# A change to a kernel

A Trainium2 kernel in Tile. Each change is traced through the code before it is run; then its result is given, and at the end why.

## The inputs

From the reference program:

~~~python
D_MODEL = 4096
BATCH = 1
SEQ = 256
DEPTH = 1
MIX_WIDTH = 2 * D_MODEL
D_SSM = MIX_WIDTH // 2
SSM_HEADDIM = 64
SSM_HEADS = D_SSM // SSM_HEADDIM
SSM_GROUPS = 8
SSM_HEADS_PER_GROUP = SSM_HEADS // SSM_GROUPS
SSM_STATE = 128
SSM_CHUNK = 128
D_XBC = D_SSM + 2 * SSM_GROUPS * SSM_STATE
D_LRU = MIX_WIDTH - D_SSM
LRU_BLOCK = 256
LRU_HEADS = D_LRU // LRU_BLOCK
LRU_C = 8.0
CONV_WIDTH = 4
NORM_EPS = 1e-5
DEEPNORM_ALPHA = (2.0 * DEPTH) ** 0.25
DEEPNORM_BETA = (8.0 * DEPTH) ** -0.25
SPLIT_SIZES = (D_SSM, D_XBC, SSM_HEADS, D_LRU, D_LRU)
SPLIT_POINTS = tuple(int(v) for v in np.cumsum(SPLIT_SIZES)[:-1])
D_IN_PROJ = sum(SPLIT_SIZES)
kernel_name = "hymba_style_ssd_rglru_deepnorm"
_first_inputs = setup_inputs
_narrow_inputs = setup_inputs
~~~

The reference program's inputs, by name, type and shape:

~~~text
x: float32 [1, 256, 4096]
w_in: float32 [1, 4096, 18496]
ssd_conv_w: float32 [1, 4, 6144]
ssd_conv_b: float32 [1, 6144]
ssd_dt_bias: float32 [1, 64]
ssd_a_log: float32 [1, 64]
ssd_d: float32 [1, 64]
ssd_norm_w: float32 [1, 4096]
lru_conv_w: float32 [1, 4, 4096]
lru_conv_b: float32 [1, 4096]
lru_wa: float32 [1, 16, 256, 256]
lru_ba: float32 [1, 16, 256]
lru_wx: float32 [1, 16, 256, 256]
lru_bx: float32 [1, 16, 256]
lru_lambda: float32 [1, 4096]
w_out: float32 [1, 8192, 4096]
ln_g: float32 [1, 4096]
ln_b: float32 [1, 4096]
~~~

## The kernel

This version passes the check below. Parts that the changes do not touch are left out, as marked.

~~~python
import contextlib
import math
import concourse.bass as bass
import concourse.tile as tile
from concourse import mybir
F32 = mybir.dt.float32
F32R = mybir.dt.float32r
I32 = mybir.dt.int32
AF = mybir.ActivationFunctionType
ALU = mybir.AluOpType
P = 128
D = 4096
S = 256
KT = D // P
NP = KT // 2
SP = (2, 4, 6, 8, 10, 12)
EPS = 1e-5
ALPHA = 2.0 ** 0.25
LAG = 3
ON_POOL = ((2, 4, 6), (1, 3))
Z0, X0, B0, C0, DT0, LX0, LG0 = 0, 4096, 8192, 9216, 10240, 10304, 14400
LCW, LCB, LBA, LBX, LLAM, SCW, SCB, SNW, MSK, NPK = 0, 128, 160, 192, 224, 256, 448, 496, 528, 534
def body(tc, xT, x, wl, ws, wz, wd, wc, wq, wg, pk, hv, ln_g, ln_b, out):
    nc = tc.nc
    act, dve, pe, pool, dma = nc.scalar, nc.vector, nc.tensor, nc.gpsimd, nc.sync.dma_start
    stack = contextlib.ExitStack()
    with stack:
        ent = stack.enter_context
        con = ent(tc.tile_pool(name="con", bufs=1))
        ap = ent(tc.tile_pool(name="ap", bufs=1))
        wp = ent(tc.tile_pool(name="wp", bufs=1))
        wk_cm = tc.tile_pool(name="wk", bufs=1)
        wk = wk_cm.__enter__()
        ps = ent(tc.tile_pool(name="ps", bufs=1, space=bass.MemoryType.PSUM))
        dram = ent(tc.tile_pool(name="dram", bufs=1, space=bass.MemoryType.DRAM))
        def bank(i, shape=(P, 512), name="acc"):
            return ps.tile(list(shape), F32, name=name, tag=f"b{i}", bufs=1)
        class Small:
            banks, n = (1, 2, 3, 7), 0
            def tile(self, shape, dtype=F32, name="mp"):
                self.n += 1
                return bank(self.banks[self.n % len(self.banks)], shape, name)
        mp = Small()
        pkt = con.tile([P, NPK], F32, name="pkt")
        hvt = con.tile([P, 3, 64], F32, name="hvt")
        ident = con.tile([P, P], F32, name="ident")
        mler = con.tile([P, P], F32R, name="mler")
        mgtr = con.tile([P, P], F32R, name="mgtr")
        mle = mler.bitcast(F32)
        mhalf = con.tile([P, 2], F32, name="mhalf")
        c8 = con.tile([P, 32], F32, name="c8")
        nc8 = con.tile([P, 32], F32, name="nc8")
        dt = con.tile([P, 2, 64], F32, name="dt")
        adh = con.tile([P, 2, 64], F32R, name="adh")
        adl = con.tile([P, 2, 64], F32R, name="adl")
        dec = con.tile([P, 64], F32, name="dec")
        ea = con.tile([P, 64], F32, name="ea")
        na = con.tile([P, 64], F32, name="na")
        def load_consts():
            dma(pkt, pk)
            for i in range(3):
                dma(hvt[:, i, :], hv[i].partition_broadcast(P))
        def make_masks():
            pool.memset(ident, 0.0)
# ... lines 65 to 72 left out
            pool.affine_select(out=mgt, in_=mgt, compare_op=ALU.is_gt, fill=0.0, base=0,
                               pattern=[[-1, P]], channel_multiplier=1)
            act.copy(mler, mle0)
            act.copy(mgtr, mgt)
        def exp_small(dst, src, n):
            xc, k, r = t2k("ex", [P, n]), t2k("ek", [P, n]), t2k("er", [P, n])
            bits = t2k("eb", [P, n], I32)
            dve.tensor_scalar(xc, src, -87.0, 89.0, op0=ALU.max, op1=ALU.min)
            dve.tensor_scalar(k, xc, math.log2(math.e), 1.5 * 2.0 ** 23, op0=ALU.mult, op1=ALU.add)
            dve.tensor_scalar(k, k, 1.5 * 2.0 ** 23, None, op0=ALU.subtract)
            dve.scalar_tensor_tensor(out=r, in0=k, scalar=-0.693359375, in1=xc, op0=ALU.mult, op1=ALU.add)
            dve.scalar_tensor_tensor(out=r, in0=k, scalar=2.12194440054690583e-4, in1=r, op0=ALU.mult, op1=ALU.add)
# ... lines 85 to 93 left out
        def softplus(dst, src, n, scale):
            def t(nm):
                return t2k(nm, [P, n])
            ax, e, z, z2, q = t("ax"), t("e"), t("z"), t("z2"), t("q")
            dve.scalar_tensor_tensor(out=ax, in0=src, scalar=-1.0, in1=src, op0=ALU.mult, op1=ALU.min)
            yield from exp_small(e, ax, n)
            dve.tensor_scalar(z2, e, 2.0, None, op0=ALU.add)
            dve.reciprocal(z, z2)
# ... lines 102 to 114 left out
        def pump():
            if 1 in state.values():
                return
            for single in (True, False):
                for q in heads:
                    if q[0] == single and not (single and hold[0]):
                        heads.remove(q)
                        state[q[1]] = 1
                        pend.append(q[2](q[1], q[3]))
                        return
        def tick():
            pump()
            for g in list(pend):
                if g not in pend:
                    continue
                try:
                    next(g)
                except StopIteration:
                    pend.remove(g)
        def flush(g):
            if g in pend:
                for _ in g:
                    pass
                pend.remove(g)
        def start(g):
            pend.append(g)
            return g
        def rawtile(shape=(P, 4, 512), name="raw"):
            return wp.tile(list(shape), F32, name=name, tag="raw", bufs=3)
        def hitile(shape=(P, 4, 512)):
            return wp.tile(list(shape), F32R, name="hi", tag="hi", bufs=3)
        def lotile(shape=(P, 4, 512)):
            return wp.tile(list(shape), F32R, name="lo", tag="lo", bufs=3)
        def rest(lo, raw, hi):
            dve.tensor_tensor(out=lo, in0=raw, in1=hi.bitcast(F32), op=ALU.subtract)
        def add(out, i0, i1):
            dve.tensor_tensor(out=out, in0=i0, in1=i1, op=ALU.add)
        def split(raw):
            hi, lo = hitile(raw.shape), lotile(raw.shape)
            act.copy(hi, raw)
            rest(lo, raw, hi)
            return hi, lo
        A = [None] * NP
        def newpair(p):
            A[p] = ap.tile([P, 8 if p in SP else 4, 2, P], F32R, name="A", tag=f"A{p}", bufs=1)
        def split_a(p, s0, raw):
            n = raw.shape[1]
            act.copy(A[p][:, s0:s0 + n, 0, :], raw)
            dve.tensor_tensor(out=A[p][:, s0:s0 + n, 1, :], in0=raw, in1=A[p][:, s0:s0 + n, 0, :].bitcast(F32),
                              op=ALU.subtract)
        def mtile(shape, dtype=F32, name="ma"):
            return wk.tile(shape, dtype, name=name, tag=tags[1], bufs=tags[2])
        def load_pair(src):
            xr = mtile([P, 4, P])
            pool.dma_start(out=xr.rearrange("p a s -> p (a s)"), in_=src)
            return xr
        def build(p, xr):
            newpair(p)
            split_a(p, 0, xr)
        def combos(p, xr):
            t = t2k("sc", [P, 4, P])
            a11, a21, a12, a22 = (xr[:, i, :] for i in range(4))
            for o, i0, i1, op in ((0, a21, a22, ALU.add), (1, t[:, 0, :], a11, ALU.subtract),
                                  (2, a21, a11, ALU.subtract), (3, a12, t[:, 1, :], ALU.subtract)):
                dve.tensor_tensor(out=t[:, o, :], in0=i0, in1=i1, op=op)
            split_a(p, 4, t)
        def three(a, p, slot, hi, lo, start, stop):
            sh, sl = A[p][:, slot, 0, :], A[p][:, slot, 1, :]
            pe.matmul(a, lhsT=sh, rhs=hi, start=start, stop=False)
            pe.matmul(a, lhsT=sh, rhs=lo, start=False, stop=False)
            pe.matmul(a, lhsT=sl, rhs=hi, start=False, stop=stop)
        tags = [10, "ma", 3]
        held = []
        def unit(prep, mm, after=None):
            ops = prep()
            drain()
            held.append((ops, mm, after))
        def drain():
            while held:
                ops, mm, after = held.pop()
                mm(ops)
                if after is not None:
                    after()
                tick()
        def cblock(chunks, banks, after, hook=None, sizes=(4,) * 8, only=None, at=(1,)):
            accs = []
            jobs = []
            k0 = 0
            for n in sizes:
                def prep(k0=k0, n=n):
                    raw = rawtile([P, n, 512]) if n > 1 else t2k("w0", [P, 1, 512])
                    dma(raw, chunks[k0 // 4][:, k0 % 4:k0 % 4 + n, :])
                    if only is not None:
                        only(k0, n)
                    return split(raw)
                def mm(ops, k0=k0, n=n):
                    hi, lo = ops
                    if not accs:
                        accs.extend(bank(i) for i in banks)
                    for k in range(n):
                        kt = k0 + k
                        for sb in range(2):
                            three(accs[sb], kt // 2, kt % 2 * 2 + sb, hi[:, k, :], lo[:, k, :],
                                  kt == 0, kt == KT - 1)
                        if kt % 2:
                            if hook is not None:
                                hook(kt // 2)
                        if k in at and k < n - 1:
                            tick()
                k0 += n
                jobs.append((prep, mm, (lambda: after(accs)) if k0 == KT else None))
            return jobs
        def run(jobs):
            for j in jobs:
                unit(*j)
        def sblock(quads, begin, after, hook=None, pre=None):
            b = {}
            final = [False]
            def get(i):
                if i not in b:
                    b[i] = bank(i - 1, name="pr")
                    return b[i], True
                return b[i], False
            for p in range(NP):
                def prep(p=p):
                    raw = rawtile()
                    dma(raw, quads[p])
                    if p not in SP:
                        return split(raw)
                    tt = rawtile(name="tt")
                    hd, ld = hitile(), lotile()
                    act.copy(hd[:, 0:3, :], raw[:, 1:4, :])
                    dve.tensor_tensor(out=tt[:, 0:2, :], in0=raw[:, 0:1, :].broadcast_to([P, 2, 512]),
                                      in1=raw[:, 1:3, :], op=ALU.subtract)
                    dve.tensor_tensor(out=tt[:, 2, :], in0=raw[:, 1, :], in1=tt[:, 1, :], op=ALU.subtract)
                    dve.tensor_tensor(out=tt[:, 3, :], in0=raw[:, 3, :], in1=tt[:, 2, :], op=ALU.subtract)
                    rest(ld[:, 0:3, :], raw[:, 1:4, :], hd[:, 0:3, :])
                    return (hd, ld) + split(tt)
                def mm(ops, p=p):
                    if p == 0 and pre is not None:
                        pre()
                    if p not in SP:
                        hi, lo = ops
                        for i, (nb, sb, h) in enumerate(((2, 0, 0), (4, 1, 0), (3, 0, 1), (8, 1, 1))):
                            a, new = get(nb)
                            for k in range(2):
                                q = 2 * k + 1 - h
                                three(a, p, 2 * k + sb, hi[:, q, :], lo[:, q, :], new and k == 0,
                                      p == NP - 1 and k == 1)
                            if i == 1:
                                tick()
                    else:
                        hd, ld, ht, lt = ops
                        for nb, slot, h, l, i in ((1, 0, hd, ld, 0), (3, 7, hd, ld, 1), (2, 2, hd, ld, 2),
                                                  (5, 4, ht, lt, 0), (7, 6, ht, lt, 1), (6, 5, ht, lt, 2),
                                                  (4, 3, ht, lt, 3)):
                            a, new = get(nb)
                            three(a, p, slot, h[:, i, :], l[:, i, :], new, p == SP[-1] and nb in (1, 5, 6, 7))
                            if nb == 2:
                                tick()
                    if hook is not None:
                        hook(p)
                    if p == SP[-1]:
                        start(begin(b, final))
                def done():
                    final[0] = True
                    if after is not None:
                        after()
                unit(prep, mm, done if p == NP - 1 else None)
        def t2k(nm, shape=None, dtype=F32):
            return wk.tile(shape or [P, 2, S], dtype, name=nm, tag="t", bufs=tags[0])
        def stage(a, tile=None):
            us = [(tile or t2k)("us", [P, 512]) for _ in range(2)]
            for sb in range(2):
                act.copy(us[sb], a[sb])
            return us
        def turn(us, c0):
            p = mp.tile([P, 2, S], F32, name="mp")
            for c in range(2):
                for sb in range(2):
                    pe.transpose(out=p[:, c, sb * P:(sb + 1) * P], in_=us[sb][:, c0 + c * P:c0 + (c + 1) * P],
                                 identity=ident)
            return p
        def conv(u, wbase, bbase, stride, chans):
            y = t2k("cv")
            for c in range(2):
                ct = chans[c]
                w = lambda j: pkt[:, wbase + j * stride + ct:wbase + j * stride + ct + 1]
                act.activation(y[:, c, :], u[:, c, :], AF.Identity, bias=pkt[:, bbase + ct:bbase + ct + 1],
                               scale=w(3))
            yield
            for c in range(2):
                ct = chans[c]
                for j in (2, 1, 0):
                    sh = 3 - j
                    o = wbase + j * stride + ct
                    dve.scalar_tensor_tensor(out=y[:, c, sh:], in0=u[:, c, :S - sh], scalar=pkt[:, o:o + 1],
                                             in1=y[:, c, sh:], op0=ALU.mult, op1=ALU.add)
                yield
            return y
        def gen_l(h, us):
            u0 = turn(us, 256)
            yield
            u = yield from conv(u0, LCW, LCB, 32, (2 * h, 2 * h + 1))
            graw = [t2k("graw") for _ in range(2)]
            for g in range(2):
                dma(graw[g], wg[h, :, g])
            uh, ul = t2k("uh", None, F32R), t2k("ul", None, F32R)
            act.copy(uh, u)
            dve.tensor_tensor(out=ul, in0=u, in1=uh.bitcast(F32), op=ALU.subtract)
            yield
            gh = wk.tile([P, 2, 2, 256], F32R, name="gh", tag="y", bufs=1)
            for g in range(2):
                act.copy(gh[:, g], graw[g])
            gl = []
            for g in range(2):
                q = wk.tile([P, 2, 256], F32R, name="gl", tag="bc", bufs=2)
                dve.tensor_tensor(out=q, in0=graw[g], in1=gh[:, g].bitcast(F32), op=ALU.subtract)
                gl.append(q)
            yield
            ps = []
            for g in range(2):
                p = mp.tile([P, 2, 256], F32, name="mp")
                for j in range(2):
                    sl = slice(j * P, (j + 1) * P)
                    for i in range(2):
                        pe.matmul(p[:, j, :], lhsT=gh[:, g, i, sl], rhs=uh[:, i, :], start=(i == 0), stop=False)
                        pe.matmul(p[:, j, :], lhsT=gh[:, g, i, sl], rhs=ul[:, i, :], start=False, stop=False)
                        pe.matmul(p[:, j, :], lhsT=gl[g][:, i, sl], rhs=uh[:, i, :], start=False, stop=(i == 1))
                ps.append(p)
                yield
            lg = turn(us, 0)
            r, gi = t2k("r"), t2k("gi")
            for g, (dst, base) in enumerate(((r, LBA), (gi, LBX))):
                for j in range(2):
                    o = base + 2 * h + j
                    act.activation(dst[:, j, :], ps[g][:, j, :], AF.Sigmoid, bias=pkt[:, o:o + 1])
# ... lines 352 to 358 left out
            if h == 0:
                while not ready:
                    next(pre)
            at, th = t2k("at"), t2k("th")
            for j in range(2):
# ... lines 364 to 382 left out
        mixd = dram.tile([2, NP, P, 2, S], F32, name="mixd")
        def gen_pre():
            load_consts()
            make_masks()
            yield
            yield from softplus(c8, pkt[:, LLAM:LLAM + 32], 32, -1.0)
            dve.tensor_scalar(nc8, c8, -8.0, None, op0=ALU.mult)
            dve.tensor_scalar(c8, c8, 8.0, None, op0=ALU.mult)
            ready.append(True)
            yield
            yield from exp_small(na, hvt[:, 1, :], 64)
        def begin_l(h):
            def f(a):
                if h == 0:
                    start(pre)
                heads.append((True, h, gen_l, stage(a, early if h == 1 else None)))
            return f
        def early(nm, shape):
            return mtile(shape, name=nm)
        def gen_ll(h, b, final):
            yield from quadrants(b, final)
            c11, c12, c21, c22 = four
            heads.append((False, h, gen_l, (c11, c21)))
            heads.append((False, h + 1, gen_l, (c12, c22)))
        four = []
        def quadrants(b, final):
            c11, c12, c21 = (mtile([P, 512], name="cc") for _ in range(3))
            c22 = wk.tile([P, 512], F32, name="cc", tag="cc", bufs=1)
            act.copy(c11, b[1])
            add(c12, c11, b[6])
            yield
# ... lines 414 to 417 left out
            yield
            while not final[0]:
                yield
            for c, nb in ((c11, 2), (c21, 4), (c12, 3), (c22, 8)):
# ... lines 422 to 425 left out
        def load_x(k0, n):
            for k in range(k0, k0 + n, 2):
                m = min(n, 2)
                xr = mtile([P, 2 * m, P])
                dma(xr.rearrange("p a s -> p (a s)").rearrange("p (k s) -> p k s", s=S),
                    xT[k // 4, :, k % 4:k % 4 + m, :])
                if k % 2 == 0:
                    newpair(k // 2)
                split_a(k // 2, k % 2 * 2, xr)
        def gen_dt(a):
# ... lines 436 to 442 left out
            p = mp.tile([P, 2, P], F32, name="mp")
# ... lines 444 to 446 left out
            rl = t2k("dtl", [P, 2, 64])
            act.copy(rl, p[:, :, 64:128])
            dve.tensor_tensor(out=raw, in0=p[:, :, 0:64], in1=rl, op=ALU.add)
            dve.tensor_tensor(out=raw, in0=raw, in1=hvt[:, 0, :].unsqueeze(1).broadcast_to([P, 2, 64]), op=ALU.add)
            yield
            fl = lambda t: t.rearrange("p a b -> p (a b)")
            yield from softplus(fl(dt), fl(raw), 128, 1.0)
            dve.scalar_tensor_tensor(out=raw, in0=dt, scalar=-1.0, in1=na.unsqueeze(1).broadcast_to([P, 2, 64]),
                                     op0=ALU.mult, op1=ALU.mult)
            dve.tensor_scalar(raw, raw, -1e36, None, op0=ALU.max)
            act.copy(adh, raw)
            dve.tensor_tensor(out=adl, in0=raw, in1=adh.bitcast(F32), op=ALU.subtract)
            for _ in range(3):
                yield
            p = mp.tile([P, 2, 64], F32, name="mp")
# ... lines 462 to 467 left out
        def dt_part(p, st):
            if p + 2 < NP:
                st[p + 2] = wk.tile([P, 2, 64], F32, name="dtw", tag="btm", bufs=2)
                dma(st[p + 2], wd[(p + 2) // 4][:, (p + 2) % 4 * 2:(p + 2) % 4 * 2 + 2, :])
            if p == 0:
                mp.banks = (1, 2, 3)
# ... lines 474 to 480 left out
            if -1 <= p < NP - 1:
                r = st.pop(p + 1)
                st["w", p + 1] = w = wk.tile([P, 2, 2, 64], F32R, name="dts", tag="cbm", bufs=2)
                act.copy(w[:, :, 0, :], r)
                dve.tensor_tensor(out=w[:, :, 1, :], in0=r, in1=w[:, :, 0, :].bitcast(F32), op=ALU.subtract)
        dts = {}
        def begin_dt():
            if "g" not in dts:
                dts["g"] = start(gen_dt(dts["a"]))
                mp.banks = (1, 2, 3, 7)
        def gen_xcombos():
            def load(i):
                p = SP[i]
                return load_pair(xT[p // 2, :, p % 2 * 2:p % 2 * 2 + 2, :].rearrange("p k s -> p (k s)"))
# ... lines 495 to 504 left out
        def head_hook(h):
            def f(p):
                if h == 3 and p == 0:
                    start(gen_xcombos())
                if h == 14 and p >= NP - 2:
                    dt_part(p - NP, dts)
                if h == 15:
                    dt_part(p, dts)
            return f
        def begin_l15(a):
            begin_l(15)(a)
            begin_dt()
        def in_source_order():
            return tc.manual_schedule(engines={mybir.EngineType.DVE, mybir.EngineType.Activation})
        def heads_first():
            while 1 in state.values() or any(not q[0] for q in heads):
                tick()
        both = ((0, 4), (5, 6))
        n = 0
        def accs():
            nonlocal n
            n += 1
            return both[(n - 1) % 2]
        pre = gen_pre()
        first = (1,) * 6 + (2,) * 13
        j0 = cblock(wl[0], accs(), begin_l(0), sizes=first, only=load_x)
        j1 = cblock(wl[1], accs(), begin_l(1), sizes=first)
        run(j for q in zip(j0, j1) for j in q)
        nl = 2
        for h in range(2, 16):
            if h % 4 > 1 or h > 13:
                run(cblock(wl[nl], accs(), begin_l(h) if h < 15 else begin_l15, hook=head_hook(h), at=(0, 2)))
                nl += 1
            elif h % 4 == 0:
                hold[0] = True
                with in_source_order():
                    sblock(wq[7 + h // 4], lambda b, f, h=h: gen_ll(h, b, f), None, pre=heads_first)
                    drain()
        bcs = {}
        def gen_bc(g, us, c0):
            for _ in range(8 if c0 else 1):
                yield
            u = turn(us, c0)
            yield
            y = yield from conv(u, SCW, SCB, 48, (32 + g, 40 + g))
            bc = wk.tile([P, 2, S], F32, name="bc", tag="bc", bufs=2)
            act.activation(bc, y, AF.Silu)
            yield
            p = mp.tile([P, 3, P], F32, name="mp")
            pe.transpose(out=p[:, 2, :], in_=bc[:, 0, 0:P], identity=ident)
            for c in range(2):
                sl = slice(c * P, (c + 1) * P)
                pe.matmul(p[:, c, :], lhsT=bc[:, 0, sl], rhs=bc[:, 1, sl], start=True, stop=True)
            btm = wk.tile([P, P], F32, name="btm", tag="btm", bufs=2)
            act.copy(btm, p[:, 2, :])
            cbm = wk.tile([P, 2, P], F32, name="cbm", tag="cbm", bufs=2)
            dve.tensor_tensor(out=cbm, in0=p[:, 0:2, :], in1=mle.unsqueeze(1).broadcast_to([P, 2, P]), op=ALU.mult)
            bcs[g] = (bc, btm, cbm)
            yield
        def gen_x(g, xb, us, c0, late):
            h0 = 8 * g + 4 * xb
            while late and hold[0]:
                yield
            for _ in range(8 if c0 else 1):
                yield
            u = turn(us, c0)
            yield
            ct = 4 * g + 2 * xb
            xc = yield from conv(u, SCW, SCB, 48, (ct, ct + 1))
            act.activation(xc, xc, AF.Silu)
            yield
            xtp = mp.tile([P, 2, 2, P], F32, name="mp")
# ... lines 577 to 581 left out
            while g not in bcs or g and g - 1 not in zdone:
                yield
            bc, btm, cbm = bcs[g]
            y = ytile(g)
            xdt = t2k("xdt", [P, 2, 4, 64])
# ... lines 587 to 600 left out
            for c in range(2):
# ... lines 602 to 608 left out
                sp = mp.tile([P, 4, P], F32, name="mp")
                fl = lambda t: t.rearrange("p a b -> p (a b)")
                pe.matmul(fl(sp), lhsT=mgtr, rhs=fl(rh), start=True, stop=False)
                pe.matmul(fl(sp), lhsT=mgtr, rhs=fl(rl), start=False, stop=True)
                L = t2k("L", [P, 4, P])
                act.activation(L, sp, AF.Exp)
                yield
                dve.tensor_tensor(out=L, in0=L, in1=cbm[:, c, :].unsqueeze(1).broadcast_to([P, 4, P]), op=ALU.mult)
                ml.append(L)
            yield
            yp = mp.tile([P, 2, 4, 64], F32, name="mp")
            sp = mp.tile([P, 2, 256], F32, name="mp")
# ... lines 621 to 624 left out
            st = t2k("st", [P, 256])
            act.copy(st, sp[:, 0, :])
            yield
            pe.matmul(sp[:, 1, :], lhsT=bc[:, 1, P:2 * P], rhs=st, start=True, stop=True)
            dve.tensor_tensor(out=ys, in0=yp, in1=ys, op=ALU.add)
            yo = t2k("yo", [P, 4, 64])
# ... lines 631 to 634 left out
        def gen_z(g, a, zs=None):
# ... lines 636 to 643 left out
            ss = wk.tile([P, 2], F32, name="ss", tag="ss", bufs=2)
            rs = wk.tile([P, 2], F32, name="rs", tag="rs", bufs=2)
# ... lines 646 to 649 left out
            dve.tensor_scalar(ss, ss, 1.0 / 512, EPS, op0=ALU.mult, op1=ALU.add)
            pool.tensor_tensor(out=rs, in0=ss, in1=mhalf, op=ALU.pow)
            yield
            for sb in range(2):
                yf = y[:, sb].rearrange("p a b -> p (a b)")
                dve.tensor_scalar(yf, yf, rs[:, sb:sb + 1], None, op0=ALU.mult)
            yield
            yield
            for sb in range(2):
                yf = y[:, sb].rearrange("p a b -> p (a b)")
                p = mp.tile([P, 4, P], F32, name="mp")
# ... lines 661 to 669 left out
            zdone.add(g)
        def gen_zz(g, b, final):
            yield from quadrants(b, final)
            c11, c12, c21, c22 = four
            start(gen_z(g, (c11, c21), (c11, c21)))
            start(gen_z(g + 1, (c12, c22), (c12, c22)))
        xg, ys, zdone, late = {g: [] for g in range(8)}, {}, set(), []
        def ytile(g):
            if g not in ys:
                ys[g] = wk.tile([P, 2, 2, 256], F32, name="y", tag="y", bufs=1)
            return ys[g]
        def settle():
            while any(q not in late for q in pend):
                tick()
        def begin_s(parts, last=False):
            def f(a):
                us = stage(a)
                for i, (g, xb) in enumerate(parts):
                    if xb is None:
                        start(gen_bc(g, us, 256 * i))
                    else:
                        xg[g].append(start(gen_x(g, xb, us, 256 * i, last)))
                        if last:
                            late.append(xg[g][-1])
            return f
        def begin_z(g):
            def f(a):
                for q in xg[g]:
                    flush(q)
                start(gen_z(g, a))
            return f
        ma = {}
        def to_lru(p):
            if p == 0:
                ma[0] = load_pair(mixd[1, 0].rearrange("p k s -> p (k s)"))
            if p + 1 < NP:
                ma[p + 1] = load_pair(mixd[1, p + 1].rearrange("p k s -> p (k s)"))
            build(p, ma.pop(p))
        for g in range(0, 8, 2):
            q = g // 2 * 3
            two = g < 6
            seq = [(ws[q], begin_s(((g, None), (g, 0)))), (ws[q + 1], begin_s(((g, 1), (g + 1, None)))),
                   (ws[q + 2], begin_s(((g + 1, 0), (g + 1, 1)), two))]
            if not two:
                seq[2:2] = [(wz[0], begin_z(g))]
                seq.append((wz[1], begin_z(g + 1)))
            for w, f in seq:
                if two and w is seq[2][0]:
                    hold[0] = True
                run(cblock(w, accs(), f, hook=to_lru if not two and w is seq[-1][0] else None))
            if two:
                with in_source_order():
                    sblock(wq[5 + g // 2], lambda b, f, g=g: gen_zz(g, b, f), None, pre=settle)
                    drain()
        spill = dram.tile([8, 2, P, 512], F32, name="spill")
        def gen_combos(half):
            def load(i):
                return load_pair(mixd[half, SP[i]].rearrange("p k s -> p (k s)"))
            nx = load(0)
            for _ in range(4):
                yield
            for i, p in enumerate(SP):
                xr = nx
                if i + 1 < len(SP):
                    nx = load(i + 1)
                combos(p, xr)
                for _ in range(4):
                    yield
        def gen_reload():
            for r in range(8):
                for sb in range(2):
                    reload(r, sb)
                yield
                yield
        def xloads(rs):
            xa = []
            for sb, r in rs:
                xa.append(t2k("xa", [P, 512]))
                pool.dma_start(out=xa[-1], in_=x[r, sb])
            return xa
        def gen_o1(r, a):
            xa = xloads(((0, r), (1, r)))
            yield
            for sb in range(2):
                dve.scalar_tensor_tensor(out=xa[sb], in0=xa[sb], scalar=ALPHA, in1=a[sb],
                                         op0=ALU.mult, op1=ALU.add)
                pool.dma_start(out=spill[r, sb], in_=xa[sb])
                yield
        def sums(b, dst, scale, tile):
            def onto(d, v):
                if scale is None:
                    add(d, d, v)
                else:
                    dve.scalar_tensor_tensor(out=d, in0=d, scalar=scale, in1=v, op0=ALU.mult, op1=ALU.add)
            u, v = tile("u"), tile("v")
            act.copy(v, b[1])
            onto(dst[0], v)
            add(u, v, b[6])
            yield
            add(v, u, b[7])
            add(u, u, b[5])
            yield
            onto(dst[1], u)
            onto(dst[2], v)
            yield
            add(v, v, b[5])
            onto(dst[3], v)
            yield
        def gen_s1(j, b, final):
            xa = xloads(((0, 2 * j), (0, 2 * j + 1), (1, 2 * j), (1, 2 * j + 1)))
            yield
            yield from sums(b, xa, ALPHA, lambda nm: t2k(nm, [P, 512]))
            while not final[0]:
                yield
            for i, nb in ((0, 2), (2, 4), (1, 3), (3, 8)):
                add(xa[i], xa[i], b[nb])
                pool.dma_start(out=spill[2 * j + i % 2, i // 2], in_=xa[i])
            yield
        run(cblock(wc[0], accs(), lambda a: start(gen_o1(0, a)),
                   hook=lambda p: start(gen_combos(1)) if p == 0 else None))
        in_order = in_source_order()
        in_order.__enter__()
        run(cblock(wc[1], accs(), lambda a: start(gen_o1(1, a))))
        def to_ssd(p):
            if p == 0:
                ma[0] = load_pair(mixd[0, 0].rearrange("p k s -> p (k s)"))
            if p + 1 < NP:
                ma[p + 1] = load_pair(mixd[0, p + 1].rearrange("p k s -> p (k s)"))
            build(p, ma.pop(p))
        fin = rg = R = Q = st = at = None
        def end_lru():
            nonlocal wk, fin, rg, st
            for q in list(pend):
                flush(q)
            wk_cm.__exit__(None, None, None)
            fin = wk = ent(tc.tile_pool(name="fin", bufs=1))
            tags[:] = 4, "t", 4
            rg = fin.tile([P, 2, D], F32, name="rg")
            st = fin.tile([P, 2, 8, 6], F32, name="bst", tag="bst", bufs=1)
        for j in range(1, 4):
            sblock(wq[j - 1], lambda b, f, j=j: gen_s1(j, b, f), end_lru if j == 3 else None,
                   hook=to_ssd if j == 3 else None)
        def gen_rows():
            nonlocal R, Q, at
            R, Q, q = (A[SP[i]][:, 4:8, :, :].rearrange("p a b s -> p (a b s)") for i in range(3))
            at = [q[:, i * P:(i + 1) * P].rearrange("p (a b) -> p a b", a=4) for i in range(2)]
            at0 = t2k("at0", [P, 4, 32])
            pool.memset(at0, 0.0)
            pool.memset(at0[:, :, 3:5], 1.0)
            for t in at:
                act.copy(t, at0)
            for q in range(2):
                G = t2k("G", [P, 512])
                pool.memset(G, 0.0)
                for j in range(4):
                    sl = slice(j * 1024 + q * 512, j * 1024 + q * 512 + 512)
                    dma(G[32 * j:32 * j + 3, :], ln_g[sl].partition_broadcast(3))
                    dma(G[32 * j + 3:32 * j + 6, :], ln_b[sl].partition_broadcast(3))
                yield
                yield
                gh, gl = t2k("Gh", [P, 512], F32R), t2k("Gl", [P, 512])
                act.copy(gh, G)
                dve.tensor_tensor(out=gl, in0=G, in1=gh.bitcast(F32), op=ALU.subtract)
                dve.tensor_scalar(gl, gl, pkt[:, MSK + 1:MSK + 2], None, op0=ALU.mult)
                dve.scalar_tensor_tensor(out=R[:, q * 512:q * 512 + 512], in0=gh.bitcast(F32),
                                         scalar=pkt[:, MSK:MSK + 1], in1=gl, op0=ALU.mult, op1=ALU.add)
                yield
        def part(sb, r):
            return rg[:, sb, r * 512:(r + 1) * 512]
        def reload(r, sb):
            pool.dma_start(out=part(sb, r), in_=spill[r, sb])
        def gcol(r):
            gc = t2k("gc", [P, 512])
            pool.dma_start(out=gc, in_=ln_g[r * 512:(r + 1) * 512].partition_broadcast(P))
            return gc
        def evac2(r, sb, a, gc):
            d = part(sb, r)
            add(d, a, d)
            yield
            dve.bn_stats(out=st[:, sb, r, :], in_=d)
            yield
            dve.tensor_tensor(out=d, in0=d, in1=gc, op=ALU.mult)
            yield
        def gen_o2(r, a):
            gc = gcol(r)
            for sb in range(2):
                yield from evac2(r, sb, a[sb], gc)
        def gen_s2(j, b, final):
            rs = [(sb, r) for sb in range(2) for r in (2 * j, 2 * j + 1)]
            dst = [part(sb, r) for sb, r in rs]
            yield from sums(b, dst, None, lambda nm: t2k(nm, [P, 512]))
            gc = [gcol(2 * j), gcol(2 * j + 1)]
            while not final[0]:
                yield
            for i, nb in ((0, 2), (2, 4), (1, 3), (3, 8)):
                add(dst[i], dst[i], b[nb])
            yield
            for i, (sb, r) in enumerate(rs):
                dve.bn_stats(out=st[:, sb, r, :], in_=dst[i])
                dve.tensor_tensor(out=dst[i], in0=dst[i], in1=gc[i % 2], op=ALU.mult)
                yield
        def finish(sb, a, gc):
            def col(nm, n=1, dtype=F32):
                return fin.tile([P, n], dtype, name=nm, tag=nm, bufs=2)
            ev = evac2(7, sb, a, gc)
            next(ev)
            next(ev)
            ag, rs, m = col("ag", 2), col("lrs"), col("lm")
            dve.bn_aggr(out=ag, in_=st[:, sb].rearrange("p a b -> p (a b)"))
            dve.tensor_scalar(rs, ag[:, 1:2], EPS, None, op0=ALU.add)
            pool.tensor_tensor(out=rs, in0=rs, in1=mhalf[:, 0:1], op=ALU.pow)
            next(ev)
            yield
            t = at[sb]
            dve.scalar_tensor_tensor(out=t[:, :, 0:2], in0=ag[:, 0:1].unsqueeze(2).broadcast_to([P, 4, 2]),
                                     scalar=-1.0, in1=rs.unsqueeze(2).broadcast_to([P, 4, 2]),
                                     op0=ALU.mult, op1=ALU.mult)
            dve.scalar_tensor_tensor(out=m, in0=ag[:, 0:1], scalar=-1.0, in1=rs, op0=ALU.mult, op1=ALU.mult)
            dve.tensor_tensor(out=t[:, :, 2], in0=m.broadcast_to([P, 4]), in1=t[:, :, 0].bitcast(F32),
                              op=ALU.subtract)
            yield
            p = mp.tile([P, P], F32, name="mp")
            pe.transpose(out=p, in_=at[sb].rearrange("p a b -> p (a b)").bitcast(F32), identity=ident)
            A6 = []
            for j in range(4):
                A6.append(Q[:, (4 * sb + j) * P:(4 * sb + j + 1) * P])
                if j == 0:
                    dve.tensor_scalar(A6[j], p, pkt[:, MSK + 2 + j:MSK + 3 + j], None, op0=ALU.mult)
                else:
                    act.activation(A6[j], p, AF.Copy, scale=pkt[:, MSK + 2 + j:MSK + 3 + j])
            yield
            for q in range(8):
                sl = slice(q * 512, (q + 1) * 512)
                p = mp.tile([P, 512], F32, name="mp")
                pe.matmul(p, lhsT=A6[q // 2], rhs=R[:, (q % 2) * 512:(q % 2) * 512 + 512], start=True, stop=True)
                if q in ON_POOL[sb]:
                    t = t2k("pc", [P, 512])
                    act.activation(rg[:, sb, sl], rg[:, sb, sl], AF.Copy, scale=rs)
                    act.copy(t, p)
                    pool.tensor_tensor(out=rg[:, sb, sl], in0=rg[:, sb, sl], in1=t, op=ALU.add)
                else:
                    dve.scalar_tensor_tensor(out=rg[:, sb, sl], in0=rg[:, sb, sl], scalar=rs, in1=p,
                                             op0=ALU.mult, op1=ALU.add)
                dma(out[sb * P:(sb + 1) * P, sl], rg[:, sb, sl])
                yield
        def first2(p):
            if p == 0:
                start(gen_combos(0))
                start(gen_reload())
        run(cblock(wc[2], (4, 5), lambda a: start(gen_o2(0, a)), hook=first2))
        run(cblock(wc[3], (0, 6), lambda a: start(gen_o2(1, a))))
        for j in (1, 2):
            sblock(wq[2 + j], lambda b, f, j=j: gen_s2(j, b, f), None)
        run(cblock(wc[4], (4, 5), lambda a: start(gen_o2(6, a)), hook=lambda p: start(gen_rows()) if p == 4 else None))
        kept, tail = {}, {}
        def half(sb, ch, ks=range(4)):
            hi, lo = kept[ch]
            for k in ks:
                kt = ch * 4 + k
                three(tail[sb], kt // 2, kt % 2 * 2 + sb, hi[:, k, :], lo[:, k, :], kt == 0, kt == KT - 1)
        def tail_job(ch):
            def prep():
                raw = rawtile()
                dma(raw, wc[5][ch])
                kept[ch] = split(raw)
            def mm(ops):
                if ch == 0:
                    mp.banks = (1, 2, 3, 4, 5, 7)
                    tail[0], tail[1] = bank(0), bank(6)
                half(0, ch)
                if 0 < ch <= 8 - LAG:
                    tick()
                    half(1, ch - 1)
            return prep, mm
        run(tail_job(ch) for ch in range(8))
        gc7 = gcol(7)
        drain()
        for q in list(pend):
            flush(q)
        def step(f, n):
            for _ in range(n):
                next(f, None)
        f0, f1 = finish(0, tail[0], gc7), finish(1, tail[1], gc7)
        step(f0, 2)
        half(1, 5)
        half(1, 6)
        step(f0, 1)
        half(1, 7, range(2))
        step(f0, 2)
        half(1, 7, range(2, 4))
        step(f1, 1)
        step(f0, 2)
        step(f1, 1)
        step(f0, 5)
        step(f1, 10)
        in_order.__exit__(None, None, None)
def kernel(x, w_in, ssd_conv_w, ssd_conv_b, ssd_dt_bias, ssd_a_log, ssd_d, ssd_norm_w, lru_conv_w, lru_conv_b,
           lru_wa, lru_ba, lru_wx, lru_bx, lru_lambda, w_out, ln_g, ln_b):
    import numpy as np
    import concourse.bacc as bacc
    from concourse.bass_utils import run_bass_kernel_spmd
    def selectors():
        row = np.arange(P) % 32
        sel = [np.isin(row, (0, 2, 3)), np.isin(row, (1, 4))] + [np.arange(P) // 32 == j for j in range(4)]
        return np.stack(sel, axis=1).astype(np.float32)
    def cols(v):
        return np.asarray(v).reshape(-1, P).T
    def chunks(w, n):
        return np.ascontiguousarray(w.reshape(-1, n, P, w.shape[1]).transpose(0, 2, 1, 3))
    x2 = np.asarray(x)[0]
    wi, wt = np.asarray(w_in)[0], np.asarray(w_out)[0]
    def quads(w):
        q = w.reshape(NP, 2, P, 2, 512)
        return np.stack([q[:, k, :, h] for k, h in ((0, 1), (0, 0), (1, 1), (1, 0))], axis=2)
    wl = [chunks(np.concatenate([wi[:, c + 256 * h:c + 256 * (h + 1)] for c in (LG0, LX0)], axis=1), 4)
          for h in (0, 1, 2, 3, 6, 7, 10, 11, 14, 15)]
    wl2 = [quads(np.concatenate([wi[:, c + 256 * h:c + 256 * (h + 1)] for h in (k, k + 1) for c in (LG0, LX0)], axis=1))
           for k in (4, 8, 12)]
    ws = []
    for g in range(0, 8, 2):
        bc = [np.concatenate([wi[:, c + P * q:c + P * (q + 1)] for c in (B0, C0)], axis=1) for q in (g, g + 1)]
        xs = [wi[:, X0 + 256 * q:X0 + 256 * (q + 1)] for q in range(2 * g, 2 * g + 4)]
        ws += [chunks(np.concatenate(q, axis=1), 4) for q in ((bc[0], xs[0]), (xs[1], bc[1]), (xs[2], xs[3]))]
    pk = np.concatenate(
        [cols(np.asarray(lru_conv_w)[0]), cols(lru_conv_b), cols(lru_ba), cols(lru_bx), cols(lru_lambda),
         cols(np.asarray(ssd_conv_w)[0]), cols(ssd_conv_b), cols(ssd_norm_w),
         selectors()], axis=1)
    ins = {
        "xT": chunks(x2.T, 4),
        "x": x2.reshape(2, P, 8, 512).transpose(2, 0, 1, 3),
        "wl": np.stack(wl),
        "ws": np.stack(ws),
        "wz": np.stack([chunks(wi[:, Z0 + 512 * g:Z0 + 512 * (g + 1)], 4) for g in (6, 7)]),
        "wd": chunks(wi[:, DT0:DT0 + 64], 8),
        "wc": np.stack([chunks(wt[D * k:D * (k + 1), 512 * r:512 * (r + 1)], 4)
                        for k, r in ((1, 0), (1, 1), (0, 0), (0, 1), (0, 6), (0, 7))]),
        "wq": np.stack([quads(wt[D * k:D * (k + 1), 1024 * j:1024 * (j + 1)])
                        for k, j in ((1, 1), (1, 2), (1, 3), (0, 1), (0, 2))]
                       + [quads(wi[:, Z0 + 512 * g:Z0 + 512 * (g + 2)]) for g in (0, 2, 4)] + wl2),
        "wg": np.stack([np.asarray(lru_wa)[0], np.asarray(lru_wx)[0]], axis=1)
        .reshape(16, 2, 2, P, 256).transpose(0, 3, 1, 2, 4),
        "pk": np.ascontiguousarray(pk),
        "hv": np.stack([np.asarray(ssd_dt_bias)[0], np.asarray(ssd_a_log)[0], np.asarray(ssd_d)[0]]),
        "ln_g": np.asarray(ln_g)[0],
        "ln_b": np.asarray(ln_b)[0],
    }
    nc = bacc.Bacc("TRN2", target_bir_lowering=False, num_devices=1)
    arrays, args = {}, []
    for name, a in ins.items():
        a = np.ascontiguousarray(a)
        arrays[f"in_{name}"] = a
        args.append(nc.dram_tensor(f"in_{name}", a.shape, mybir.dt.from_np(a.dtype), kind="ExternalInput").ap())
    args.append(nc.dram_tensor("out_0", (S, D), F32, kind="ExternalOutput").ap())
    with tile.TileContext(nc) as tc:
        body(tc, *args)
    r = run_bass_kernel_spmd(nc, [arrays], core_ids=[0])
    return r.results[0]["out_0"].reshape(1, S, D)
~~~

## The check

Each version is built for the chip and then run in the instruction-level simulator with its race detector on. The run must end, and the outputs must be finite and agree with the reference within bounds. A version can fail by a data race, a semaphore race, a deadlock, NaN or inf, wrong values, a read of memory that it has not written, or a refusal by the build. The simulator fills memory that was never written with NaN and refuses most reads of bytes that still belong to an earlier tile. Tile gives a tile its slot at its first write; tiles of one tag take their slots in the order in which the code first writes them, while other ready work may be reordered; a deadlock over slots is found when the kernel is built.

## Change 1, to the kernel above

~~~diff
--- before.py
+++ after.py
@@ -17,7 +17,7 @@
 EPS = 1e-5
 ALPHA = 2.0 ** 0.25
 LAG = 3
-ON_POOL = ((2, 4, 6), (1, 3))
+ON_POOL = ((2,), (1, 3, 5))
 Z0, X0, B0, C0, DT0, LX0, LG0 = 0, 4096, 8192, 9216, 10240, 10304, 14400
 LCW, LCB, LBA, LBX, LLAM, SCW, SCB, SNW, MSK, NPK = 0, 128, 160, 192, 224, 256, 448, 496, 528, 534
 def body(tc, xT, x, wl, ws, wz, wd, wc, wq, wg, pk, hv, ln_g, ln_b, out):
@@ -313,24 +313,29 @@
                 yield
             return y
         def gen_l(h, us):
-            u0 = turn(us, 256)
-            yield
-            u = yield from conv(u0, LCW, LCB, 32, (2 * h, 2 * h + 1))
             graw = [t2k("graw") for _ in range(2)]
             for g in range(2):
                 dma(graw[g], wg[h, :, g])
+            yield
+            u0 = turn(us, 256)
+            yield
+            cv = conv(u0, LCW, LCB, 32, (2 * h, 2 * h + 1))
+            next(cv)
+            gh = wk.tile([P, 2, 2, 256], F32R, name="gh", tag="y", bufs=1)
+            for g in range(2):
+                act.copy(gh[:, g], graw[g])
+            yield
+            gl = []
+            for g in range(2):
+                next(cv)
+                q = wk.tile([P, 2, 256], F32R, name="gl", tag="bc", bufs=2)
+                dve.tensor_tensor(out=q, in0=graw[g], in1=gh[:, g].bitcast(F32), op=ALU.subtract)
+                gl.append(q)
+                yield
+            u = yield from cv
             uh, ul = t2k("uh", None, F32R), t2k("ul", None, F32R)
             act.copy(uh, u)
             dve.tensor_tensor(out=ul, in0=u, in1=uh.bitcast(F32), op=ALU.subtract)
-            yield
-            gh = wk.tile([P, 2, 2, 256], F32R, name="gh", tag="y", bufs=1)
-            for g in range(2):
-                act.copy(gh[:, g], graw[g])
-            gl = []
-            for g in range(2):
-                q = wk.tile([P, 2, 256], F32R, name="gl", tag="bc", bufs=2)
-                dve.tensor_tensor(out=q, in0=graw[g], in1=gh[:, g].bitcast(F32), op=ALU.subtract)
-                gl.append(q)
             yield
             ps = []
             for g in range(2):
@@ -538,7 +543,7 @@
             elif h % 4 == 0:
                 hold[0] = True
                 with in_source_order():
-                    sblock(wq[7 + h // 4], lambda b, f, h=h: gen_ll(h, b, f), None, pre=heads_first)
+                    sblock(wq[8 + h // 4], lambda b, f, h=h: gen_ll(h, b, f), None, pre=heads_first)
                     drain()
         bcs = {}
         def gen_bc(g, us, c0):
@@ -719,7 +724,7 @@
                 run(cblock(w, accs(), f, hook=to_lru if not two and w is seq[-1][0] else None))
             if two:
                 with in_source_order():
-                    sblock(wq[5 + g // 2], lambda b, f, g=g: gen_zz(g, b, f), None, pre=settle)
+                    sblock(wq[6 + g // 2], lambda b, f, g=g: gen_zz(g, b, f), None, pre=settle)
                     drain()
         spill = dram.tile([8, 2, P, 512], F32, name="spill")
         def gen_combos(half):
@@ -733,7 +738,7 @@
                 if i + 1 < len(SP):
                     nx = load(i + 1)
                 combos(p, xr)
-                for _ in range(4):
+                for _ in range(4 if half else 2):
                     yield
         def gen_reload():
             for r in range(8):
@@ -854,11 +859,11 @@
             gc = gcol(r)
             for sb in range(2):
                 yield from evac2(r, sb, a[sb], gc)
-        def gen_s2(j, b, final):
-            rs = [(sb, r) for sb in range(2) for r in (2 * j, 2 * j + 1)]
+        def gen_s2(r0, b, final):
+            rs = [(sb, r) for sb in range(2) for r in (r0, r0 + 1)]
             dst = [part(sb, r) for sb, r in rs]
             yield from sums(b, dst, None, lambda nm: t2k(nm, [P, 512]))
-            gc = [gcol(2 * j), gcol(2 * j + 1)]
+            gc = [gcol(r0), gcol(r0 + 1)]
             while not final[0]:
                 yield
             for i, nb in ((0, 2), (2, 4), (1, 3), (3, 8)):
@@ -917,10 +922,8 @@
                 start(gen_combos(0))
                 start(gen_reload())
         run(cblock(wc[2], (4, 5), lambda a: start(gen_o2(0, a)), hook=first2))
-        run(cblock(wc[3], (0, 6), lambda a: start(gen_o2(1, a))))
-        for j in (1, 2):
-            sblock(wq[2 + j], lambda b, f, j=j: gen_s2(j, b, f), None)
-        run(cblock(wc[4], (4, 5), lambda a: start(gen_o2(6, a)), hook=lambda p: start(gen_rows()) if p == 4 else None))
+        for j in range(3):
+            sblock(wq[3 + j], lambda b, f, j=j: gen_s2(2 * j + 1, b, f), (lambda: start(gen_rows())) if j == 2 else None)
         kept, tail = {}, {}
         def half(sb, ch, ks=range(4)):
             hi, lo = kept[ch]
@@ -930,7 +933,7 @@
         def tail_job(ch):
             def prep():
                 raw = rawtile()
-                dma(raw, wc[5][ch])
+                dma(raw, wc[3][ch])
                 kept[ch] = split(raw)
             def mm(ops):
                 if ch == 0:
@@ -960,7 +963,9 @@
         step(f1, 1)
         step(f0, 2)
         step(f1, 1)
-        step(f0, 5)
+        step(f0, 1)
+        step(f1, 1)
+        step(f0, 4)
         step(f1, 10)
         in_order.__exit__(None, None, None)
 def kernel(x, w_in, ssd_conv_w, ssd_conv_b, ssd_dt_bias, ssd_a_log, ssd_d, ssd_norm_w, lru_conv_w, lru_conv_b,
@@ -1002,9 +1007,9 @@
         "wz": np.stack([chunks(wi[:, Z0 + 512 * g:Z0 + 512 * (g + 1)], 4) for g in (6, 7)]),
         "wd": chunks(wi[:, DT0:DT0 + 64], 8),
         "wc": np.stack([chunks(wt[D * k:D * (k + 1), 512 * r:512 * (r + 1)], 4)
-                        for k, r in ((1, 0), (1, 1), (0, 0), (0, 1), (0, 6), (0, 7))]),
-        "wq": np.stack([quads(wt[D * k:D * (k + 1), 1024 * j:1024 * (j + 1)])
-                        for k, j in ((1, 1), (1, 2), (1, 3), (0, 1), (0, 2))]
+                        for k, r in ((1, 0), (1, 1), (0, 0), (0, 7))]),
+        "wq": np.stack([quads(wt[D * k:D * (k + 1), 512 * r:512 * (r + 2)])
+                        for k, r in ((1, 2), (1, 4), (1, 6), (0, 1), (0, 3), (0, 5))]
                        + [quads(wi[:, Z0 + 512 * g:Z0 + 512 * (g + 2)]) for g in (0, 2, 4)] + wl2),
         "wg": np.stack([np.asarray(lru_wa)[0], np.asarray(lru_wx)[0]], axis=1)
         .reshape(16, 2, 2, P, 256).transpose(0, 3, 1, 2, 4),
~~~

### Trace

1. The diff in order.
   - `ON_POOL` becomes `((2,), (1, 3, 5))`: which of the eight final slices of `rg` go through a `pc` tile (tag `t`).
   - `gen_l`: `graw` (tag `t`), `gh` (tag `y`) and `gl` (tag `bc`) move ahead of and into the conv, which is now stepped with `next(cv)`.
   - `wq[8 + h // 4]` and `wq[6 + g // 2]`: shifted indices.
   - `gen_combos`: 2 yields per pair for half 0. It touches `A` slots 4..7 and tag `t`.
   - `gen_s2` takes `r0`.
   - Output phase: one `cblock`, then three `sblock`s, with `gen_rows` started by the last one's `after`. The blocks on `wc[3]` and `wc[4]` are removed.
   - The tail reads `wc[3]`; the final steps are reordered.
   - Host: `wc` has four entries and `wq` has six output entries before the z and LRU ones.

2. Host indices. `wc` is (1,0),(1,1),(0,0),(0,7). The body uses `wc[0]` and `wc[2]` for row block 0, `wc[1]` for block 1, and `wc[3]` for block 7. `wq[0..2]` start at rows 2, 4, 6, and `gen_s1` with j=1..3 uses `2 * j`: 2, 4, 6. `wq[3..5]` start at 1, 3, 5, and `2 * j + 1` gives 1, 3, 5. The z entries are 6, 7, 8 (g=0, 2, 4 gives 6, 7, 8). The LRU entries are 9, 10, 11 (h=4, 8, 12). Blocks 0..7 are each covered once.

3. `gen_l`: does `u = yield from cv` return the conv tile? `conv` yields once after the activations and once per c, so three times. One `next(cv)` plus two in the loop consume those; `yield from cv` then resumes into `return y`. Before the `ps` loop there are 6 yields, as before. `graw` is read by `gh` and `gl` only after its DMA is written in the code. The tag-`t` tiles ahead of `uh` remain `graw` twice and `cv`. Where the head releases its state lies in the omitted lines of `gen_l`, so this overlap is not counted further.

4. Combos: are slots 4..7 rewritten before the first S2 block reads them? `first2` starts the generator at p=0, just before the tick at k=1. The cblock gives 8 units of 2 ticks, 16 in all, the last two of them in the drain that follows `prep` of sblock p=0. The generator's nexts 1 to 4 only wait; `combos` for i=0 falls on tick 5, then 7, 9, 11, 13, and i=5 on tick 15. All six precede the first matmul of the sblock. `gen_reload` emits r=7 on tick 15 too. The order holds.

5. PSUM between wc[2] and the first sblock. The accumulators are b4 and b5. The sblock opens b1, b3, b2, b7 at p=0, and b0, b4, b6, b5 at p=2. `gen_o2(0)` emits its add from b4 at the tick ending the cblock and its add from b5 on its fourth next, inside p=1. Both reads are emitted before p=2 reopens those banks.

6. `gen_rows` timing. It rewrites slots 4..7 of `A[2]`, `A[4]`, `A[6]`. `after` runs once p=15 of the last sblock is emitted, and every combo read by then precedes it. That overwrite is ordered by Tile. What else lives in tag `t` at that moment? `end_lru` set `tags[:] = 4, "t", 4`, so `t2k` has 4 slots there.

7. `gen_s2` for j=2, by ticks.
   - It starts at the end of p=12. Next 1 comes in that drain, 2 and 3 in p=13, 4 and 5 in p=14. Next 5 runs `gc = [gcol(r0), gcol(r0 + 1)]`, after u and v have had their last reads (next 4). Next 6 waits in p=15.
   - Drain of p=15: `done` sets `final[0]` and starts `gen_rows`. Tick A follows: `gen_s2` next 7 emits the four adds and yields. `gen_rows` next 1 creates `at0` and its two copies, then `G` and its DMAs, and yields. Held so far: gc0, gc1, at0, G, which is four.
   - Tick B (after tail chunk 0, whose `mm` has no tick): `gen_s2` does i=0 with gc0. `gen_rows` takes its second yield.
   - Tick C (inside tail chunk 1, `0 < ch`): `gen_s2` does i=1 with gc1, then yields. `gen_rows` emits `act.copy(gh, G)` and `dve.tensor_tensor(out=gl, in0=G, ...)`.
   - Ticks D and E: i=2 with gc0 and i=3 with gc1, since the loop reads `gc[i % 2]`.

8. Can `gl` get a slot at tick C? `Gh` takes at0's slot, free once the two copies are done. That leaves gc0 (i=2 still to come), gc1 (i=3 still to come), G (read by the very subtraction that first writes `gl`) and Gh (read by that subtraction and the next). All four slots are held. Could the multiplies i=2 and i=3 run ahead? They are DVE instructions, and so is the subtraction. `in_order = in_source_order()` was entered before `wc[1]` and exits only at the end of the body; it names `EngineType.DVE`. So DVE must issue the `gl` subtraction first, which waits on gc0 or gc1, whose last readers stand behind it on DVE. That is a cycle.

9. Did the removed block break this cycle? Formerly `gen_rows` started at p=4 of the `wc[4]` cblock, after two units' four ticks, by which time i=0..3 had all been emitted and both gc tiles could free. The removed cblock was what separated them.

10. Remaining places. `finish` on half 1 now takes one more step between f0's steps. The totals still suffice: f0 is stepped 2+1+2+2+1+4 and f1 1+1+1+10, each enough for its eight slices. A new `pc` add on GpSimd reads only SBUF (`rg` and `t`), which is legal: the Trainium skill's PSUM page bars GpSimd from PSUM, and `act.copy(t, p)` moves the data out first.

11. Weighing. Indices, combos and banks close. The tag-`t` count at tick C gives a cycle that follows from printed lines and the source order of DVE, on every schedule. The forecast is that the build reports a deadlock over slots in `gen_rows` against `gen_s2`, before any value is computed.

Verdict before the run: it deadlocks (chance of passing: 6 in 100).

### Result

The version deadlocked.

~~~text
DeadlockException: Deadlock detected!
Tile Gl_16936 (needed by I-16938, InstTensorTensor from kernel.py::837) is waiting for a slot of tag 't' of pool 'fin' (bufs=4); all of that tag's slots are held by G_16883, Gh_16935, gc_16840, gc_16842.
Tile raw_17063 (needed by I-17064, InstDMACopy from kernel.py::936) is waiting for a slot of tag 'raw' (without tag= or offset=, a tile's tag is its name) of pool 'wp' (bufs=3); all of that tag's slots are held by raw_16965, raw_17003, raw_17033.
If the tiles on a line above must be live at the same time, raise bufs= for their tag or give some of them another tag.
  line 1028, in kernel: with tile.TileContext(nc) as tc:
~~~

## Trying a fix

Step 8 found it: `Gl_16936` waits on `G_16883`, `Gh_16935`, `gc_16840` and `gc_16842`, the four slots counted there; `raw_17063` only queues behind stalled DVE. `gen_rows` must emit `gl` after both `gc` reads; two opening yields supply that without another slot.

~~~diff
--- before.py
+++ after.py
@@ -817,4 +817,6 @@
         def gen_rows():
             nonlocal R, Q, at
+            for _ in range(2):
+                yield
             R, Q, q = (A[SP[i]][:, 4:8, :, :].rearrange("p a b s -> p (a b s)") for i in range(3))
             at = [q[:, i * P:(i + 1) * P].rearrange("p (a b) -> p a b", a=4) for i in range(2)]
~~~

`Gh` and `Gl` move from tick C to tick E, where `gen_s2`, earlier in `pend`, has already emitted i=3, so both `gc` slots free without later DVE work. `at0` and `G` take the slots of u and v at tick C. `gen_rows` ends at tick I, before `gcol(7)`. The remaining risk is a fault that the build never reached, in the reordered `finish` steps or in the values from the interleaved `gen_l`. Chance of passing: 88 in 100.

The patched version passed the check.

The run confirms that delaying `gen_rows` cures the cycle; the patched version was not run on a chip. "must emit `gl` after both `gc` reads" is too strong: by the code, the last read of gc0, at i=2, would free one slot for `gl`, so one yield would break this cycle. Given up are two ticks of overlap with `gen_s2`; `gen_l` stays as changed.

## Why change 1 failed

Tile gives a slot at the first write, as the check's text says, and `in_source_order()` lists DVE, so a first write there never issues when every slot of its tag is held by a tile whose last reader is that same instruction or stands later on DVE. In the kernel before the change, `gen_rows` started at `p == 4` of the `wc[4]` block, after four further ticks had emitted i=0 to i=3.

On a chip. The build stops while the instructions are being ordered, so no program exists and nothing reaches a chip.

The trace in hindsight. Three details slip. Step 8 says that `Gh` is read by the subtraction and the next instruction, but the next one is the `tensor_scalar` on `gl`, and `Gh` is read again by the `scalar_tensor_tensor` after it. Step 4 says that nexts 1 to 4 only wait, though next 1 also issues `load(0)`. Step 6 says that `gen_rows` rewrites slots 4..7 of `A[2]`, `A[4]` and `A[6]`, but it writes those of `A[2]` and only slot 4 of `A[6]`; it takes just a view of `A[4]`, which `finish` writes through `Q`. Step 8 decided the case on the tick count of step 7, which recounts: `gen_s2` reaches its gc tiles on its fifth next and i=1 on its ninth, the tick in which `gen_rows` makes its third. Step 9's account of the removed block also recounts: two units give four ticks. Step 3 left the omitted lines of `gen_l` open; the patched version leaves that function as changed and passed, which settles it for the simulator. Step 8 took the meaning of `in_source_order()` from its name and arguments, and the message agrees.

To carry over. When a generator's start is moved or the block between two generators is removed under a fixed engine order, count tick by tick which tiles of the shared tag still have a reader that is the next first write itself, as with `G` here, or that must follow it in that order, and compare the count with `bufs`.
